# A change to a kernel

A Trainium2 kernel in Tile. Each change is traced through the code before it is run; then its result is given, and at the end why.

## The inputs

From the reference program:

~~~python
D_MODEL = 1024
BATCH = 1
SEQ = 512
DEPTH = 2
CHUNK = 64
N_B_LAYERS = DEPTH // 2
N_A_LAYERS = DEPTH - N_B_LAYERS
SSM_EXPAND = 2
SSM_D_INNER = SSM_EXPAND * D_MODEL
SSM_HEAD_DIM = 64
SSM_HEADS = SSM_D_INNER // SSM_HEAD_DIM
SSM_GROUPS = 8
SSM_HEADS_PER_GROUP = SSM_HEADS // SSM_GROUPS
SSM_STATE = 128
SSM_CONV = 4
SSM_CONV_DIM = SSM_D_INNER + 2 * SSM_GROUPS * SSM_STATE
SSM_IN_DIM = 2 * SSM_D_INNER + 2 * SSM_GROUPS * SSM_STATE + SSM_HEADS
SSD_CHUNK = CHUNK
DT_MIN = 0.001
DT_MAX = 0.1
DIFF_HEAD_DIM = 64
DIFF_V_DIM = 2 * DIFF_HEAD_DIM
DIFF_HEADS = D_MODEL // DIFF_V_DIM
DIFF_WIDTH = DIFF_HEADS * DIFF_V_DIM
KV_DIM = DIFF_HEADS * 2 * DIFF_HEAD_DIM + DIFF_WIDTH
Q_BLOCK = 128
ALIBI_MAX_EXP = 8.0
EPS = 1e-5
kernel_name = "yoco_mamba2_diffattn_alibi_trunk"
_drawn_inputs = setup_inputs
def setup_inputs(seed: int = 0) -> dict:
    key = jax.random.key(seed)
    ks = jax.random.split(key, 18)
    f32 = jnp.float32
    def nrm(k, shape, scale):
        return jax.random.normal(k, shape, f32) * scale
    def gain(k, shape):
        return 1.0 + 0.05 * jax.random.normal(k, shape, f32)
    x = jax.random.normal(ks[0], (BATCH, SEQ, D_MODEL), f32)
    a_norm_g = gain(ks[1], (N_A_LAYERS, D_MODEL))
    a_w_in = nrm(ks[2], (N_A_LAYERS, D_MODEL, SSM_IN_DIM), D_MODEL ** -0.5)
    a_conv_w = nrm(ks[3], (N_A_LAYERS, SSM_CONV, SSM_CONV_DIM), SSM_CONV ** -0.5)
    a_conv_b = nrm(ks[4], (N_A_LAYERS, SSM_CONV_DIM), 0.01)
    u = jax.random.uniform(ks[5], (N_A_LAYERS, SSM_HEADS), f32)
    dt0 = jnp.exp(u * (math.log(DT_MAX) - math.log(DT_MIN)) + math.log(DT_MIN))
    a_dt_bias = dt0 + jnp.log(-jnp.expm1(-dt0))
    a_a_log = jnp.log(jax.random.uniform(ks[6], (N_A_LAYERS, SSM_HEADS), f32, 1.0, 16.0))
    a_d_skip = gain(ks[7], (N_A_LAYERS, SSM_HEADS))
    a_gate_norm_g = gain(ks[8], (N_A_LAYERS, SSM_D_INNER))
    a_w_out = nrm(ks[9], (N_A_LAYERS, SSM_D_INNER, D_MODEL), SSM_D_INNER ** -0.5)
    kv_norm_g = gain(ks[10], (D_MODEL,))
    w_kv = nrm(ks[11], (D_MODEL, KV_DIM), D_MODEL ** -0.5)
    b_norm_g = gain(ks[12], (N_B_LAYERS, D_MODEL))
    b_w_in = nrm(ks[13], (N_B_LAYERS, D_MODEL, 2 * DIFF_WIDTH), D_MODEL ** -0.5)
    b_lambda = nrm(ks[14], (N_B_LAYERS, 4, DIFF_HEAD_DIM), 0.1)
    b_sub_g = gain(ks[15], (N_B_LAYERS, DIFF_V_DIM))
    b_w_out = nrm(ks[16], (N_B_LAYERS, DIFF_WIDTH, D_MODEL), DIFF_WIDTH ** -0.5)
    final_norm_g = gain(ks[17], (D_MODEL,))
    return {"x": x, "a_norm_g": a_norm_g, "a_w_in": a_w_in, "a_conv_w": a_conv_w,
            "a_conv_b": a_conv_b, "a_dt_bias": a_dt_bias, "a_a_log": a_a_log,
            "a_d_skip": a_d_skip, "a_gate_norm_g": a_gate_norm_g, "a_w_out": a_w_out,
            "kv_norm_g": kv_norm_g, "w_kv": w_kv, "b_norm_g": b_norm_g, "b_w_in": b_w_in,
            "b_lambda": b_lambda, "b_sub_g": b_sub_g, "b_w_out": b_w_out,
            "final_norm_g": final_norm_g}
def setup_inputs(seed=0):
    import zlib
    import numpy as np
    out = dict(_drawn_inputs(seed))
    spreads = {}
    factors = {'a_conv_b': 5.005, 'kv_norm_g': 3.068, 'b_norm_g': 3.04, 'b_sub_g': 4.391}
    for name, (base, spread) in spreads.items():
        noise = np.random.default_rng([zlib.crc32(name.encode()), seed]).standard_normal(out[name].shape)
        drawn = base * np.exp(spread * noise) if base else spread * noise
        out[name] = __import__('jax').numpy.asarray(drawn.astype(out[name].dtype))
    for name, factor in factors.items():
        out[name] = (out[name] * factor).astype(out[name].dtype)
    return out
~~~

## The kernel

This version passes the check below.

~~~python
import math
from contextlib import ExitStack
import concourse.bass as bass
import concourse.tile as tile
from concourse import mybir
from concourse.masks import make_identity
from concourse._compat import with_exitstack
F32 = mybir.dt.float32
F32R = mybir.dt.float32r
I32 = mybir.dt.int32
AF = mybir.ActivationFunctionType
ALU = mybir.AluOpType
AX = mybir.AxisListType
PSUM = bass.MemoryType.PSUM
P = 128
S = 512
D = 1024
NT = S // P
KD = D // P
G = 8
R = 4
HD = 64
H = 32
NQ = 4
DH = 8
EPS = 1e-5
LAM0 = 0.8 - 0.6 * math.exp(-0.3)
BIG = 1e30
ROOT2 = (1024.0 / 27.0) ** 2
ORDER_B = "v0 k0k1 q0t0 q1t1 k2k3 q2t2 v1 q3t3 k4k5 q4t4 v2 q5t5 k6k7 q6t6 b0 v3 q7t7 b1 c2 c3".split()
C_CW, C_CB, C_GA, C_GK, C_GB, C_GG, C_SG, C_DTB, C_AL = 0, 128, 160, 168, 176, 184, 200, 201, 202
N_PAR = 203
class Ordered:
    def __init__(self, tc, engine):
        self.tc, self.engine, self.on = tc, engine, False
    def __getattr__(self, name):
        op = getattr(self.engine, name)
        def call(*args, **kw):
            i = op(*args, **kw)
            if self.on:
                self.tc.keep_in_program_order(i)
            return i
        return call
@with_exitstack
def trunk(ctx, tc, x, x_t, par, w_dt, w_in, w_out, w_kvqg, w_bo, d_skip, lam_qk, fin_g, out):
    nc = tc.nc
    V, A, T = (Ordered(tc, e) for e in (nc.vector, nc.scalar, nc.tensor))
    GP = nc.gpsimd
    const = ctx.enter_context(tc.tile_pool(name="const", bufs=1))
    res = ctx.enter_context(tc.tile_pool(name="res", bufs=1))
    wp = ctx.enter_context(tc.tile_pool(name="wp", bufs=2))
    small = ctx.enter_context(tc.tile_pool(name="small", bufs=2))
    psum = ctx.enter_context(tc.tile_pool(name="psum", bufs=1, space=PSUM))
    def mm_bank(name):
        return psum.tile([P, 512], F32, tag="mm", name=name, bufs=4)
    turns = [0, 1]
    def ss_bank(name):
        turns[0] += 1
        tag = "mm" if turns[0] % turns[1] >= 3 else "ss"
        return psum.tile([P, 512], F32, tag=tag, name=name, bufs=3 if tag == "ss" else 4)
    def long_bank(name):
        return psum.tile([P, 512], F32, tag="long", name=name)
    order_a = "z0 g0 g1 z1 g2 g3 z2 g4 o0 g5 z3 g6 g7 o1 o2 o3".split()
    segs = []
    for it in order_a + ORDER_B:
        segs += [(it[0], int(it[1]) if len(it) == 2 else it, k) for k in range(2 if it[0] in "zgo" else 1)]
    prm = const.tile([P, N_PAR], F32, name="prm")
    nc.scalar.dma_start(prm[:], par)
    x_tok = res.tile([P, NT, D], F32, name="x_tok")
    ident = const.tile([P, P], F32, name="ident")
    make_identity(nc, ident)
    sg1 = const.tile([P, 1], F32, name="sg1")
    def source(seg):
        kind, a, b = seg
        if kind == "z":
            return w_in[a * 6 + b], [prm[:, C_GA + 4 * b + i:C_GA + 4 * b + i + 1] for i in range(4)]
        if kind == "g":
            return w_in[(a // 2) * 6 + 2 + (a % 2) * 2 + b], [prm[:, C_GA + 4 * b + i:C_GA + 4 * b + i + 1] for i in range(4)]
        if kind == "o":
            return w_out[a * 2 + b], [prm[:, C_GG + 4 * a + i:C_GG + 4 * a + i + 1] for i in range(4)]
        if kind in "bc":
            return w_bo[a], None
        name = f"v{a}" if kind == "v" else a
        at = C_GK if kind in "vk" else C_GB
        return w_kvqg[[i for i in ORDER_B if i[0] not in "bc"].index(name)], [prm[:, at + i:at + i + 1] for i in range(8)]
    ready = {}
    fetched = [0]
    def load(i):
        seg = segs[i]
        src, gains = source(seg)
        nk = 8 if seg[0] in "vkqt" else 4
        w = 2048 // nk
        raw = wp.tile([P, nk, w], F32, tag="raw", name=f"raw{i}", bufs=2)
        fetched[0] += 1
        def split():
            pool, tags = (bp, ("dec", "dec")) if seg == ("o", 3, 1) else (wp, ("whi", "wlo"))
            hi, lo = (pool.tile([P, nk, w], F32R, tag=tag, name=f"{n}{i}", bufs=2) for n, tag in zip(("whi", "wlo"), tags))
            ready[seg] = (hi, lo)
            def head(k):
                if gains:
                    A.activation(hi[:, k, :], raw[:, k, :], AF.Copy, scale=gains[k])
                else:
                    A.copy(hi[:, k, :], raw[:, k, :])
            def rest(k):
                if gains:
                    V.scalar_tensor_tensor(out=lo[:, k, :], in0=raw[:, k, :], scalar=gains[k],
                                           in1=hi[:, k, :].bitcast(F32), op0=ALU.mult, op1=ALU.subtract)
                else:
                    V.tensor_tensor(out=lo[:, k, :], in0=raw[:, k, :], in1=hi[:, k, :].bitcast(F32), op=ALU.subtract)
            return [(head, rest, k) for k in range(nk)]
        if i == 0:
            for k in range(nk):
                load_x(k)
                nc.sync.dma_start(raw[:, k, :], src[:, k * w:(k + 1) * w])
        else:
            nc.sync.dma_start(raw.rearrange("p k n -> p (k n)"), src)
        return split
    def lay(piece):
        head, rest, k = piece[:3]
        head(k)
        rest(k)
    def fetch(upto):
        while fetched[0] < min(upto, len(segs)):
            for piece in load(fetched[0])():
                lay(piece)
    def use(seg):
        fetch(segs.index(seg) + 3)
        return ready.pop(seg)
    loaded = {}
    pieces = []
    clock = [0]
    put_off = []
    def later(n, fn):
        put_off.append((clock[0] + n, fn))
    def flush():
        while put_off:
            put_off.sort(key=lambda e: e[0])
            put_off.pop(0)[1]()
    def use_b(seg, first=None, pace=None):
        i = segs.index(seg)
        while pieces:
            lay(pieces.pop(0))
        if i + 2 < len(segs) and fetched[0] == i + 2:
            loaded[i + 2] = load(i + 2)
        if seg == ("o", 3, 0):
            for piece in loaded.pop(i + 2)():
                lay(piece)
        if i + 1 in loaded:
            new = loaded.pop(i + 1)()
            pace = pace or 32 // len(new)
            pieces.extend(p + (pace if k else first or pace,) for k, p in enumerate(new))
        return ready.pop(seg)
    def paced(gen):
        at = 0
        for n in gen:
            at += n
            clock[0] += n
            put_off.sort(key=lambda e: e[0])
            while put_off and put_off[0][0] <= clock[0]:
                put_off.pop(0)[1]()
            if pieces and at >= pieces[0][3]:
                lay(pieces.pop(0))
                at = 0
            yield n
    def mm3(ps, lhs, rhs, first, last):
        (lh, ll), (rh, rl) = lhs, rhs
        T.matmul(ps, lhsT=lh, rhs=rh, start=first, stop=False)
        T.matmul(ps, lhsT=lh, rhs=rl, start=False, stop=False)
        T.matmul(ps, lhsT=ll, rhs=rh, start=False, stop=last)
    def rsqrt(v, n, tag, bufs=2):
        y = small.tile([P, n], F32, tag=f"{tag}_y", name=f"{tag}_y", bufs=bufs)
        c = small.tile([P, n], F32, tag=f"{tag}_c", name=f"{tag}_c", bufs=bufs)
        iy = small.tile([P, n], I32, tag=f"{tag}_i", name=f"{tag}_i", bufs=bufs)
        def vyy():
            if n == 1:
                V.scalar_tensor_tensor(out=c, in0=y, scalar=v, in1=y, op0=ALU.mult, op1=ALU.mult)
            else:
                V.tensor_tensor(out=c, in0=y, in1=v, op=ALU.mult)
                V.tensor_tensor(out=c, in0=c, in1=y, op=ALU.mult)
        V.tensor_scalar(out=iy, in0=v.bitcast(I32), scalar1=1, scalar2=None, op0=ALU.logical_shift_right)
        V.tensor_scalar(out=y.bitcast(I32), in0=iy, scalar1=-1.0, scalar2=float(0x5F3759DF - 2 ** 31), op0=ALU.mult, op1=ALU.add)
        vyy()
        V.scalar_tensor_tensor(out=c, in0=c, scalar=-10.0 / 3.0, in1=c, op0=ALU.add, op1=ALU.mult)
        V.scalar_tensor_tensor(out=y, in0=c, scalar=5.0, in1=y, op0=ALU.add, op1=ALU.mult)
        vyy()
        V.scalar_tensor_tensor(out=y, in0=c, scalar=-64.0 / 3.0, in1=y, op0=ALU.add, op1=ALU.mult)
        return y
    def root1(ss, vb, k, tag):
        s, y, c, nv = (small.tile([P, 1], F32, tag=f"{tag}_{i}", name=f"{tag}_{i}", bufs=2) for i in "sycn")
        A.activation(s, ss, AF.Sqrt, scale=k, bias=vb)
        def rest():
            V.tensor_scalar(out=nv, in0=ss, scalar1=-k, scalar2=vb, op0=ALU.mult, op1=ALU.subtract)
            V.reciprocal(y, s)
            V.tensor_scalar(out=c, in0=y, scalar1=nv, scalar2=y, op0=ALU.mult, op1=ALU.mult)
            V.tensor_scalar(out=y, in0=c, scalar1=3.0, scalar2=y, op0=ALU.add, op1=ALU.mult)
            return y
        return rest
    def run(gen):
        for _ in gen:
            pass
    done = set()
    dense = [None]
    def fill(n):
        for _ in range(n):
            next(dense[0], None)
    def until(key):
        while key not in done:
            next(dense[0], None)
    def squares(ss, t, sq=None):
        if sq is None:
            sq = small.tile([P, D], F32, tag="wide", name=f"sq{t}", bufs=2)
        A.activation(sq, x_tok[:, t, :], AF.Square, accum_out=ss[:, t:t + 1])
    def scales(tag, ss):
        V.tensor_scalar(out=ss, in0=ss, scalar1=ROOT2 / D, scalar2=ROOT2 * EPS, op0=ALU.mult, op1=ALU.add)
        col = res.tile([P, NT], F32, tag="r_col", name=f"{tag}r_col")
        V.tensor_copy(col, rsqrt(ss, NT, "y"))
        w = small.tile([P, NT + 1, P], F32, tag="wide", name=f"{tag}diag", bufs=2)
        GP.memset(w[:, NT], 1.0)
        for t in range(NT):
            GP.tensor_tensor(out=w[:, t], in0=ident, in1=col[:, t:t + 1].to_broadcast([P, P]), op=ALU.mult)
        ps = long_bank(f"{tag}ps_r")
        T.matmul(ps, lhsT=w[:, NT], rhs=w[:, 0:NT].rearrange("p t n -> p (t n)"), start=True, stop=True)
        row = res.tile([P, S], F32, tag="r_row", name=f"{tag}r_row")
        A.copy(row, ps)
        return col, row
    def turn_rows(tag, t, xn, hh, hl):
        for b in range(2):
            ps = ss_bank(f"{tag}tp{t}_{b}")
            for i in range(4):
                k = 4 * b + i
                T.transpose(ps[:, i * P:(i + 1) * P], xn[:, k * P:(k + 1) * P], ident)
            psv = ps.rearrange("p (k n) -> p k n", n=P)
            oh = hh[:, 4 * b:4 * b + 4, t * P:(t + 1) * P]
            A.copy(oh, psv)
            later(2, lambda b=b, psv=psv, oh=oh: V.tensor_tensor(out=hl[:, 4 * b:4 * b + 4, t * P:(t + 1) * P], in0=psv,
                                                                 in1=oh.bitcast(F32), op=ALU.subtract))
    def new_h(tag):
        return [res.tile([P, KD, S], F32R, tag=f"hT_{i}", name=f"{tag}_{i}") for i in ("hi", "lo")]
    def tok_mm(ps, t, b, w):
        tk = slice(t * P, (t + 1) * P)
        for k in range(4):
            kk = 4 * b + k
            mm3(ps, (hh[:, kk, tk], hl[:, kk, tk]), (w[0][:, k, :], w[1][:, k, :]), b == 0 and k == 0, b == 1 and k == 3)
            yield
    hh, hl = new_h("a")
    sctx = ExitStack()
    sm = sctx.enter_context(tc.tile_pool(name="setup", bufs=1))
    bctx = ExitStack()
    bp = bctx.enter_context(tc.tile_pool(name="bp", bufs=1))
    bp2 = bctx.enter_context(tc.tile_pool(name="bp2", bufs=2))
    zt = {}
    yT = {}
    conv_out = {}
    def z_out(j, t, ps):
        zs = bp2.tile([P, 512], F32, tag="zs", name=f"zs{j}_{t}", bufs=6)
        A.activation(zs, ps, AF.Silu, scale=r_col[:, t:t + 1])
        zt[j, t] = zs
    warm = ss_bank("warm")
    for i in range(24):
        T.transpose(warm[:, 0:P], ident, ident)
    xt = [bp2.tile([P, 2, S], F32, tag="yl", name=f"xt{i}", bufs=4) for i in range(4)]
    def load_x(k):
        nc.sync.dma_start(xt[k // 2][:, k % 2, :], x_t[:, k, :])
    def split_x(k):
        A.copy(hh[:, k, :], xt[k // 2][:, k % 2, :])
        V.tensor_tensor(out=hl[:, k, :], in0=xt[k // 2][:, k % 2, :], in1=hh[:, k, :].bitcast(F32), op=ALU.subtract)
    first = load(0)()
    wh, wl = ready.pop(("z", 0, 0))
    for k in range(4, KD):
        load_x(k)
    pz0 = [mm_bank(f"pz0_{t}") for t in range(NT)]
    V.on = A.on = True
    for k in range(4):
        split_x(k)
        lay(first[k])
    V.on = A.on = False
    for k in range(4):
        for t in range(NT):
            tk = slice(t * P, (t + 1) * P)
            mm3(pz0[t], (hh[:, k, tk], hl[:, k, tk]), (wh[:, k, :], wl[:, k, :]), k == 0, False)
    for k in range(4, KD):
        split_x(k)
    fetch(2)
    for t in range(NT):
        nc.sync.dma_start(x_tok[:, t, :], x[t * P:(t + 1) * P, :])
    ss = sm.tile([P, NT], F32, name="ass")
    for t in range(NT):
        squares(ss, t)
    r_col, r_row = scales("a", ss)
    V.tensor_scalar(out=sg1, in0=prm[:, C_SG:C_SG + 1], scalar1=0.5 * (1.0 - LAM0), scalar2=None, op0=ALU.mult)
    dtw_raw = sm.tile([P, KD, H], F32, name="dtw_raw")
    nc.sync.dma_start(dtw_raw[:], w_dt)
    dwh = bp2.tile([P, KD, NQ, H], F32R, tag="yh", name="dwh", bufs=4)
    dwl = bp2.tile([P, KD, NQ, H], F32R, tag="yl", name="dwl", bufs=4)
    for k in range(KD):
        src = dtw_raw[:, k, :].unsqueeze(1).to_broadcast([P, NQ, H])
        gk = prm[:, C_GA + k:C_GA + k + 1]
        A.activation(dwh[:, k], src, AF.Copy, scale=gk)
        V.scalar_tensor_tensor(out=dwl[:, k], in0=src, scalar=gk, in1=dwh[:, k].bitcast(F32), op0=ALU.mult, op1=ALU.subtract)
    ps_dt = ss_bank("ps_dt")
    for k in range(KD):
        mm3(ps_dt, (dwh[:, k].rearrange("p c h -> p (c h)"), dwl[:, k].rearrange("p c h -> p (c h)")),
            (hh[:, k, :], hl[:, k, :]), k == 0, k == KD - 1)
    pre = sm.tile([P, P], F32, name="pre")
    for c in range(NQ):
        sl = slice(c * H, (c + 1) * H)
        V.tensor_tensor(out=pre[sl, :], in0=ps_dt[sl, c * P:(c + 1) * P], in1=r_row[sl, c * P:(c + 1) * P], op=ALU.mult)
    V.tensor_scalar(out=pre, in0=pre, scalar1=prm[:, C_DTB:C_DTB + 1], scalar2=None, op0=ALU.add)
    e1 = sm.tile([P, P], F32, name="e1")
    A.activation(e1, pre, AF.Abs)
    A.activation(e1, e1, AF.Exp, scale=-1.0)
    q1 = sm.tile([P, P], F32, name="q1")
    V.tensor_scalar(out=q1, in0=e1, scalar1=2.0, scalar2=None, op0=ALU.add)
    V.reciprocal(q1, q1)
    V.tensor_tensor(out=q1, in0=q1, in1=e1, op=ALU.mult)
    q2 = sm.tile([P, P], F32, name="q2")
    V.tensor_tensor(out=q2, in0=q1, in1=q1, op=ALU.mult)
    pl = sm.tile([P, P], F32, name="pl")
    V.tensor_scalar(out=pl, in0=q2, scalar1=2.0 / 17.0, scalar2=None, op0=ALU.mult)
    for m in (15, 13, 11, 9, 7, 5, 3):
        V.scalar_tensor_tensor(out=pl, in0=pl, scalar=2.0 / m, in1=q2, op0=ALU.add, op1=ALU.mult)
    V.scalar_tensor_tensor(out=pl, in0=pl, scalar=2.0, in1=q1, op0=ALU.add, op1=ALU.mult)
    dtp = sm.tile([P, P], F32, name="dtp")
    V.scalar_tensor_tensor(out=dtp, in0=pre, scalar=0.0, in1=pl, op0=ALU.max, op1=ALU.add)
    ea = sm.tile([P, 1], F32, name="ea")
    A.activation(ea, prm[:, C_AL:C_AL + 1], AF.Exp)
    adt = sm.tile([P, P], F32, name="adt")
    V.tensor_scalar(out=adt, in0=dtp, scalar1=ea, scalar2=-1.0, op0=ALU.mult, op1=ALU.mult)
    ones = sm.tile([P, P], F32, name="ones")
    GP.memset(ones, 1.0)
    acs = sm.tile([P, P], F32, name="acs")
    V.tensor_tensor_scan(out=acs, data0=ones, data1=adt, initial=0.0, op0=ALU.mult, op1=ALU.add)
    acs_d = tc.dram_tile([H, NQ, P], F32, name="acs_d")
    for c in range(NQ):
        nc.sync.dma_start(acs_d[:, c, :], acs[c * H:(c + 1) * H, :])
    toe = sm.tile([P, P], F32, name="toe")
    A.activation(toe, acs, AF.Exp, scale=-1.0, bias=acs[:, P - 1:P])
    dsk = const.tile([P, H], F32, name="dsk")
    nc.scalar.dma_start(dsk[:], d_skip.partition_broadcast(P))
    w0 = use(("z", 0, 1))
    for t in range(NT):
        run(tok_mm(pz0[t], t, 1, w0))
        z_out(0, t, pz0[t])
    ps_tt = ss_bank("ps_tt")
    for i, src in enumerate((dtp, acs, toe)):
        T.transpose(ps_tt[:, i * P:(i + 1) * P], src, ident)
    tok = const.tile([P, 4, NQ, H], F32, name="tok")
    V.tensor_copy(tok[:, 0:3].rearrange("p a c h -> p (a c h)"), ps_tt[:, 0:3 * P])
    A.activation(tok[:, 3], tok[:, 1], AF.Exp)
    dt_tok, acs_tok, toe_tok, eacs_tok = (tok[:, i] for i in range(4))
    def z_proj(j):
        pz = [mm_bank(f"pz{j}_{t}") for t in range(NT)]
        for b in range(2):
            w = use(("z", j, b))
            for t in range(NT):
                yield from tok_mm(pz[t], t, b, w)
                if b:
                    z_out(j, t, pz[t])
    def conv(ps, ft, name, bufs):
        xc = bp2.tile([P, S], F32, tag=f"xc_{name}", name=f"xc{ft}", bufs=bufs)
        cw = [prm[:, C_CW + 4 * ft + k:C_CW + 4 * ft + k + 1] for k in range(4)]
        u = small.tile([P, S], F32, tag="wide", name=f"u{ft}", bufs=2)
        V.tensor_tensor(out=u, in0=ps, in1=r_row, op=ALU.mult)
        A.activation(xc, u, AF.Identity, scale=cw[3], bias=prm[:, C_CB + ft:C_CB + ft + 1])
        for k in (2, 1, 0):
            d = 3 - k
            V.scalar_tensor_tensor(out=xc[:, d:], in0=u[:, :S - d], scalar=cw[k], in1=xc[:, d:], op0=ALU.mult, op1=ALU.add)
        A.activation(xc, xc, AF.Silu)
        return xc
    def group_proj(g):
        pg = [mm_bank(f"pg{g}_{i}") for i in range(4)]
        fts = [(16 + g, "b", 1), (24 + g, "c", 2), (2 * g, "x0", 1), (2 * g + 1, "x1", 1)]
        outs = []
        for b in range(2):
            wh, wl = use(("g", g, b))
            for i in range(4):
                cs = slice(i * P, (i + 1) * P)
                for k in range(4):
                    kk = 4 * b + k
                    mm3(pg[i], (wh[:, k, cs], wl[:, k, cs]), (hh[:, kk, :], hl[:, kk, :]),
                        b == 0 and k == 0, b == 1 and k == 3)
                    yield
                if b:
                    outs.append(conv(pg[i], *fts[i]))
        conv_out[g] = outs
    def out_mm(po, j, t, w):
        tk = slice(t * P, (t + 1) * P)
        for k in range(4):
            yh, yl = yT[2 * j + k // 2]
            mm3(po, (yh[:, k % 2, tk], yl[:, k % 2, tk]), (w[0][:, k, :], w[1][:, k, :]), k == 0, k == 3)
            yield
    def out_proj(j):
        for n in range(2 if j < 3 else 1):
            w = (use if j < 3 else use_b)(("o", j, n))
            ns = slice(n * 512, (n + 1) * 512)
            for t in range(NT):
                po = mm_bank(f"po{j}_{n}_{t}")
                yield from out_mm(po, j, t, w)
                V.tensor_tensor(out=x_tok[:, t, ns], in0=po, in1=x_tok[:, t, ns], op=ALU.add)
                if j == 3:
                    sq = small.tile([P, S], F32, tag="wide", name=f"sq3_{t}", bufs=2)
                    A.activation(sq, x_tok[:, t, ns], AF.Square, accum_out=bss[:, 0, t:t + 1])
    def stream_a():
        for it in order_a[1:]:
            j = int(it[1])
            yield from {"z": z_proj, "g": group_proj, "o": out_proj}[it[0]](j)
            done.add(it)
        while True:
            yield
    bss = small.tile([P, 2, NT], F32, name="bss", bufs=1)
    decs = {}
    def decays(j):
        for g in (2 * j, 2 * j + 1):
            hs = slice(R * g, R * g + R)
            dec = bp.tile([P, R, NQ, P], F32, tag="dec", name=f"dec{g}", bufs=2)
            nc.sync.dma_start(dec.rearrange("p h c l -> p (h c l)"),
                                acs_d[hs].rearrange("h c l -> (h c l)").partition_broadcast(P))
            een = small.tile([P, R, 2], F32, tag="een", name=f"een{g}")
            GP.tensor_copy(een, dec[:, :, 1:3, P - 1])
            for h in range(R):
                GP.tensor_tensor(out=dec[:, h], in0=dec[:, h], in1=acs_tok[:, :, R * g + h].unsqueeze(2).to_broadcast([P, NQ, P]), op=ALU.subtract)
                GP.affine_select(out=dec[:, h], in_=dec[:, h], compare_op=ALU.is_ge, fill=-BIG, base=0,
                                 pattern=[[0, NQ], [1, P]], channel_multiplier=-1)
            decs[g] = (dec, een)
        for g in (2 * j, 2 * j + 1):
            dec, een = decs[g]
            A.activation(een, een, AF.Exp)
            for h in range(0, R, 2):
                A.activation(dec[:, h:h + 2], dec[:, h:h + 2], AF.Exp)
    def ssd(g):
        bc, cc, x0, x1 = conv_out.pop(g)
        xc = (x0, x1)
        dec, een = decs.pop(g)
        hs = slice(R * g, R * g + R)
        pcb = long_bank(f"pcb{g}")
        for c in range(NQ):
            cs = slice(c * P, (c + 1) * P)
            T.matmul(pcb[:, cs], lhsT=bc[:, cs], rhs=cc[:, cs], start=True, stop=True)
        pbt = ss_bank(f"pbt{g}")
        for c in range(3):
            T.transpose(pbt[:, c * P:(c + 1) * P], bc[:, c * P:(c + 1) * P], ident)
        bt = bp.tile([P, 3, P], F32, tag="bt", name=f"bt{g}")
        A.copy(bt.rearrange("p c n -> p (c n)"), pbt[:, 0:3 * P])
        xdt = bp.tile([P, NQ, R, HD], F32, tag="xdt", name=f"xdt{g}")
        dx = bp.tile([P, NQ, R, HD], F32, tag="dx", name=f"dx{g}")
        for j in range(2):
            pxt = ss_bank(f"pxt{g}_{j}")
            for c in range(NQ):
                T.transpose(pxt[:, c * P:(c + 1) * P], xc[j][:, c * P:(c + 1) * P], ident)
            pv = pxt.rearrange("p (c h e) -> p c h e", h=2, e=HD)
            h2 = slice(R * g + 2 * j, R * g + 2 * j + 2)
            V.tensor_tensor(out=xdt[:, :, 2 * j:2 * j + 2, :], in0=pv, in1=dt_tok[:, :, h2].unsqueeze(3).to_broadcast([P, NQ, 2, HD]), op=ALU.mult)
            V.tensor_tensor(out=dx[:, :, 2 * j:2 * j + 2, :], in0=pv,
                            in1=dsk[:, h2].unsqueeze(1).unsqueeze(3).to_broadcast([P, NQ, 2, HD]), op=ALU.mult)
        xe = bp.tile([P, 3, R, HD], F32, tag="xe", name=f"xe{g}")
        for c in range(3):
            GP.tensor_tensor(out=xe[:, c], in0=xdt[:, c], in1=toe_tok[:, c, hs].unsqueeze(2).to_broadcast([P, R, HD]), op=ALU.mult)
        for h in range(R):
            V.tensor_tensor(out=dec[:, h], in0=dec[:, h], in1=pcb.rearrange("p (c l) -> p c l", l=P), op=ALU.mult)
        hst = bp.tile([P, 3, R, HD], F32, tag="hst", name=f"hst{g}")
        hsf = hst.rearrange("p c h e -> p c (h e)")
        psA = ss_bank(f"psA{g}")
        for c in range(2):
            T.matmul(psA[:, c * 256:(c + 1) * 256], lhsT=bt[:, c, :], rhs=xe[:, c].rearrange("p h e -> p (h e)"), start=True, stop=True)
        A.copy(hsf[:, 0], psA[:, 0:256])
        GP.tensor_tensor(out=hst[:, 1], in0=hst[:, 0], in1=een[:, :, 0:1].to_broadcast([P, R, HD]), op=ALU.mult)
        V.tensor_tensor(out=hsf[:, 1], in0=psA[:, 256:512], in1=hsf[:, 1], op=ALU.add)
        psB = ss_bank(f"psB{g}")
        T.matmul(psB[:, 0:256], lhsT=bt[:, 2, :], rhs=xe[:, 2].rearrange("p h e -> p (h e)"), start=True, stop=True)
        GP.tensor_tensor(out=hst[:, 2], in0=hst[:, 1], in1=een[:, :, 1:2].to_broadcast([P, R, HD]), op=ALU.mult)
        V.tensor_tensor(out=hsf[:, 2], in0=psB[:, 0:256], in1=hsf[:, 2], op=ALU.add)
        ss4 = small.tile([P, NQ], F32, tag="ss4", name=f"ss4{g}")
        tmp = bp.tile([P, NQ, R, HD], F32, tag="tmp", name=f"tmp{g}")
        pyd = []
        for q in range(2):
            pyd.append(ss_bank(f"pyd{g}_{q}"))
            for c in (2 * q, 2 * q + 1):
                for h in range(R):
                    o = (c % 2) * 256 + h * HD
                    T.matmul(pyd[q][:, o:o + HD], lhsT=dec[:, h, c, :], rhs=xdt[:, c, h, :], start=True, stop=True)
            dq = dx[:, 2 * q:2 * q + 2].rearrange("p c h e -> p c (h e)")
            V.tensor_tensor(out=dq, in0=pyd[q].rearrange("p (c e) -> p c e", c=2), in1=dq, op=ALU.add)
        if g % 2 and g < G - 1:
            decays((g + 1) // 2)
        po1 = ss_bank(f"po1{g}")
        T.matmul(po1[:, 256:512], lhsT=cc[:, P:2 * P], rhs=hsf[:, 0], start=True, stop=True)
        po2 = ss_bank(f"po2{g}")
        for c in (2, 3):
            T.matmul(po2[:, (c - 2) * 256:(c - 1) * 256], lhsT=cc[:, c * P:(c + 1) * P], rhs=hsf[:, c - 1], start=True, stop=True)
        V.tensor_tensor(out=tmp[:, 1], in0=po1[:, 256:512].rearrange("p (h e) -> p h e", e=HD),
                        in1=eacs_tok[:, 1, hs].unsqueeze(2).to_broadcast([P, R, HD]), op=ALU.mult)
        V.tensor_tensor(out=tmp[:, 2:4], in0=po2.rearrange("p (c h e) -> p c h e", h=R, e=HD),
                        in1=eacs_tok[:, 2:4, hs].unsqueeze(3).to_broadcast([P, 2, R, HD]), op=ALU.mult)
        zo = (g % 2) * 256
        u = dx.rearrange("p c h e -> p c (h e)")
        tm = tmp.rearrange("p c h e -> p c (h e)")
        for c in range(NQ):
            if c:
                GP.tensor_tensor(out=u[:, c], in0=u[:, c], in1=tm[:, c], op=ALU.add)
            V.tensor_tensor(out=u[:, c], in0=u[:, c], in1=zt[g // 2, c][:, zo:zo + 256], op=ALU.mult)
            A.activation(tm[:, c], u[:, c], AF.Square, accum_out=ss4[:, c:c + 1])
        v4 = small.tile([P, NQ], F32, tag="v4", name=f"v4{g}")
        V.tensor_scalar(out=v4, in0=ss4, scalar1=ROOT2 / 256.0, scalar2=ROOT2 * EPS, op0=ALU.mult, op1=ALU.add)
        r4 = rsqrt(v4, NQ, "y")
        for c in range(NQ):
            A.activation(tm[:, c], u[:, c], AF.Copy, scale=r4[:, c:c + 1])
        yh = bp2.tile([P, 2, S], F32R, tag="yh", name=f"yh{g}", bufs=4)
        yl = bp2.tile([P, 2, S], F32R, tag="yl", name=f"yl{g}", bufs=4)
        for j in range(2):
            pyt = ss_bank(f"pyt{g}_{j}")
            for c in range(NQ):
                T.transpose(pyt[:, c * P:(c + 1) * P], tm[:, c, j * P:(j + 1) * P], ident)
            A.copy(yh[:, j, :], pyt)
            V.tensor_tensor(out=yl[:, j, :], in0=pyt, in1=yh[:, j, :].bitcast(F32), op=ALU.subtract)
        yT[g] = (yh, yl)
    decays(0)
    dense[0] = stream_a()
    for g in range(G):
        until(f"g{g}")
        ssd(g)
    until("o3")
    hh, hl = new_h("b")
    done.clear()
    xn = {}
    def row_norm(t, po):
        y = x_tok[:, t, 512:D]
        def square():
            xn[t] = small.tile([P, D], F32, tag="wide", name=f"xn{t}", bufs=2)
            A.activation(xn[t][:, 512:D], y, AF.Square, accum_out=bss[:, 1, t:t + 1])
            rest = root1(bss[:, 1, t:t + 1], bss[:, 0, t:t + 1], 4.0 / D, "b")
            later(3, lambda: root(rest))
        def root(rest):
            r = rest()
            later(2, lambda: A.activation(xn[t], x_tok[:, t], AF.Copy, scale=r))
        later(1, lambda: V.tensor_tensor(out=y, in0=po, in1=y, op=ALU.add))
        later(3, square)
    def last_rows():
        w = use_b(("o", 3, 1), pace=2)
        for t in range(NT):
            po = mm_bank(f"po3_1_{t}")
            for _ in out_mm(po, 3, t, w):
                yield 2
            row_norm(t, po)
    due = [0.0]
    def beside(n):
        due[0] += n
        while due[0] > 0:
            due[0] -= next(dense[0], due[0])
    T.on = V.on = A.on = True
    later(9, lambda: V.tensor_scalar(out=bss[:, 0], in0=bss[:, 0], scalar1=4.0 / D, scalar2=4.0 * EPS, op0=ALU.mult, op1=ALU.add))
    dense[0] = paced(last_rows())
    beside(24)
    turn_rows("b", 0, xn[0], hh, hl)
    run(dense[0])
    turn_rows("b", 1, xn[1], hh, hl)
    bctx.close()
    sctx.close()
    turns[:] = [0, 4]
    cp = ctx.enter_context(tc.tile_pool(name="cp", bufs=1))
    cp2 = ctx.enter_context(tc.tile_pool(name="cp2", bufs=2))
    v_sb = cp.tile([P, NT, D], F32, name="v_sb")
    def v_proj(n):
        wh, wl = use_b(("v", n, 0), *((18, 2) if n == 0 else ()))
        cs = slice(n * 256, (n + 1) * 256)
        for t in range(NT):
            pv = mm_bank(f"pv{n}_{t}")
            tk = slice(t * P, (t + 1) * P)
            for k in range(KD):
                mm3(pv[:, 0:256], (hh[:, k, tk], hl[:, k, tk]), (wh[:, k, :], wl[:, k, :]), k == 0, k == KD - 1)
                yield 1
            A.copy(v_sb[:, t, cs], pv[:, 0:256])
    q_lo = [cp.tile([P, 2, S], F32R, name=f"q_lo{i}") for i in range(2)]
    kT, qT, gT, oT = {}, {}, {}, {}
    def feat_proj(pair):
        wh, wl = use_b((pair[0], pair, 0))
        for i in range(2):
            kind, h = pair[2 * i], int(pair[2 * i + 1])
            pf = mm_bank(f"p{kind}{h}")
            cs = slice(i * P, (i + 1) * P)
            for k in range(KD):
                mm3(pf, (wh[:, k, cs], wl[:, k, cs]), (hh[:, k, :], hl[:, k, :]), k == 0, k == KD - 1)
                yield 2
            if kind == "t":
                th = small.tile([P, S], F32, tag="wide", name=f"th{h}", bufs=2)
                A.activation(th, pf, AF.Tanh, scale=0.5)
                gt = cp2.tile([P, S], F32, tag="gt", name=f"gt{h}", bufs=3)
                V.scalar_tensor_tensor(out=gt, in0=th, scalar=1.0, in1=pf, op0=ALU.add, op1=ALU.mult)
                gT[h] = gt
            else:
                two = cp2.tile([P, 2, S], F32R, tag=f"{kind}2", name=f"{kind}2_{h}", bufs=4 if kind == "k" else 2)
                for m in range(2):
                    own, far = slice(64 * m, 64 * m + 64), slice(64 - 64 * m, 128 - 64 * m)
                    A.copy(two[own, m, :], pf[own, :])
                    if kind == "q":
                        A.copy(two[far, m, :], pf[own, :])
                    V.tensor_tensor(out=two[far, m, :] if kind == "k" else q_lo[h % 2][own, m, :], in0=pf[own, :],
                                    in1=two[own, m, :].bitcast(F32), op=ALU.subtract)
                (kT if kind == "k" else qT)[h] = two
            done.add(f"{kind}{h}")
    def bo_mm(pb, w, h, t, n):
        oh, ol = oT[h]
        tk = slice(t * P, (t + 1) * P)
        k = h % 2
        mm3(pb, (oh[:, tk], ol[:, tk]), (w[0][:, 2 * k + n, :], w[1][:, 2 * k + n, :]), k == 0, k == 1)
    def b_out(p):
        w = use_b(("b", p, 0))
        for t in range(NT):
            for n in range(2):
                ns = slice(n * 512, (n + 1) * 512)
                pb = mm_bank(f"pb{p}_{t}_{n}")
                for k in range(2):
                    bo_mm(pb, w, 2 * p + k, t, n)
                    yield 2
                V.tensor_tensor(out=x_tok[:, t, ns], in0=pb, in1=x_tok[:, t, ns], op=ALU.add)
    def stream_b():
        for it in ORDER_B:
            if it[0] == "c":
                yield from rows()
                return
            yield from b_out(int(it[1])) if it[0] == "b" else v_proj(int(it[1])) if it[0] == "v" else feat_proj(it)
            done.add(it)
    st = {}
    def scores(h, t):
        if t == 0:
            bias = cp2.tile([P, S], F32, tag="bias", name=f"bias{h}")
            V.tensor_scalar(out=bias, in0=dist, scalar1=-(2.0 ** (2 - h)), scalar2=None, op0=ALU.mult)
            st[h] = (bias, small.tile([P, 2, NT], F32, tag="mx", name=f"mx{h}"),
                     small.tile([P, 2, NT], F32, tag="sums", name=f"sums{h}"), [],
                     small.tile([P, NT], F32, tag="ratio", name=f"ratio{h}"), long_bank(f"po{h}"), [],
                     cp2.tile([P, NT, P], F32, tag="on", name=f"on{h}", bufs=2),
                     small.tile([P, NT], F32, tag="o_ss", name=f"o_ss{h}"))
        bias, mx, sums, s = st[h][0:4]
        k2, q2, ql = kT[h], qT[h], q_lo[h % 2]
        n = (t + 1) * P
        tq = slice(t * P, (t + 1) * P)
        s.append([cp2.tile([P, S], F32, tag=f"s{i}", name=f"s{h}_{t}_{i}", bufs=2) for i in range(2)])
        for i in range(2):
            ps = ss_bank(f"sc{h}_{t}_{i}")
            T.matmul(ps[:, :n], lhsT=q2[:, i, tq], rhs=k2[:, i, :n], start=True, stop=False)
            T.matmul(ps[:, :n], lhsT=ql[:, i, tq], rhs=k2[:, i, :n], start=False, stop=True)
            so = s[t][i][:, :n]
            V.tensor_tensor_reduce(out=so, in0=ps[:, :n], in1=bias[:, S - n:], scale=-0.125, scalar=3e38,
                                   op0=ALU.add, op1=ALU.min, accum_out=mx[:, i, t:t + 1])
            A.activation(so, so, AF.Exp, scale=-1.0, bias=mx[:, i, t:t + 1], accum_out=sums[:, i, t:t + 1])
    def turn(h, t):
        sums, s, c, po, wT = st[h][2:7]
        n = (t + 1) * P
        ct = c[:, t:t + 1]
        V.reciprocal(ct, sums[:, 1, t:t + 1])
        V.scalar_tensor_tensor(out=ct, in0=ct, scalar=nlam, in1=sums[:, 0, t:t + 1], op0=ALU.mult, op1=ALU.mult)
        w = s[t][0][:, :n]
        V.scalar_tensor_tensor(out=w, in0=s[t][1][:, :n], scalar=ct, in1=w, op0=ALU.mult, op1=ALU.add)
        pt = ss_bank(f"pt{h}_{t}")
        for b in range(t + 1):
            T.transpose(pt[:, b * P:(b + 1) * P], w[:, b * P:(b + 1) * P], ident)
        wT.append(cp2.tile([P, S], F32, tag="wT", name=f"wT{h}_{t}"))
        A.copy(wT[t][:, :n], pt[:, :n])
    def values(h, t):
        po, wT, on, ss = st[h][5:9]
        for b in range(t + 1):
            T.matmul(po[:, t * P:(t + 1) * P], lhsT=wT[t][:, b * P:(b + 1) * P], rhs=v_sb[:, b, h * P:(h + 1) * P], start=b == 0, stop=b == t)
        A.copy(on[:, t], po[:, t * P:(t + 1) * P])
        sq = cp2.tile([P, P], F32, tag="sq", name=f"sq{h}_{t}")
        A.activation(sq, on[:, t], AF.Square, accum_out=ss[:, t:t + 1])
    def norm_tile(h, t, beside_root=lambda: None):
        sums = st[h][2]
        po, wT, on, ss = st[h][5:9]
        vb = small.tile([P, 1], F32, tag="vb", name=f"vb{h}_{t}", bufs=2)
        V.tensor_scalar(out=vb, in0=sums[:, 0, t:t + 1], scalar1=4.0 * EPS, scalar2=sums[:, 0, t:t + 1], op0=ALU.mult, op1=ALU.mult)
        rest = root1(ss[:, t:t + 1], vb, 4.0 / P, "o1")
        beside_root()
        r = rest()
        A.activation(on[:, t], on[:, t], AF.Copy, scale=r)
    def norm_head(h, a=0, b=NT):
        sums = st[h][2]
        po, wT, on, ss = st[h][5:9]
        tag = "o" if b - a == NT else f"o{b - a}_"
        v = small.tile([P, b - a], F32, tag=f"{tag}_v", name=f"o_v{h}_{a}", bufs=2 if b - a == NT else 1)
        V.scalar_tensor_tensor(out=v, in0=sums[:, 0, a:b], scalar=ROOT2 * EPS, in1=sums[:, 0, a:b], op0=ALU.mult, op1=ALU.mult)
        V.scalar_tensor_tensor(out=v, in0=ss[:, a:b], scalar=ROOT2 / P, in1=v, op0=ALU.mult, op1=ALU.add)
        r = rsqrt(v, b - a, tag, 2 if b - a == NT else 1)
        V.tensor_tensor(out=on[:, a:b], in0=on[:, a:b], in1=r.unsqueeze(2).to_broadcast([P, b - a, P]), op=ALU.mult)
    def gate_head(h, a=0, b=NT):
        on = st[h][7]
        pt = ss_bank(f"pot{h}_{a}")
        cs = slice(a * P, b * P)
        for t in range(a, b):
            T.transpose(pt[:, t * P:(t + 1) * P], on[:, t, :], ident)
        if a == 0:
            oT[h] = [cp2.tile([P, S], F32R, tag=f"o{i}", name=f"o{i}{h}", bufs=4) for i in "hl"]
        oh, ol = oT[h]
        og = pt if b - a < NT else cp2.tile([P, S], F32, tag="og", name=f"og{h}_{a}", bufs=1)
        V.scalar_tensor_tensor(out=og[:, cs], in0=pt[:, cs], scalar=sg1[:, 0:1], in1=gT[h][:, cs], op0=ALU.mult, op1=ALU.mult)
        A.copy(oh[:, cs], og[:, cs])
        V.tensor_tensor(out=ol[:, cs], in0=og[:, cs], in1=oh[:, cs].bitcast(F32), op=ALU.subtract)
    dense[0] = paced(stream_b())
    due[0] = 0.0
    beside(8)
    turn_rows("b", 2, xn[2], hh, hl)
    beside(8)
    turn_rows("b", 3, xn[3], hh, hl)
    beside(16)
    flush()
    disti = cp2.tile([P, S], I32, tag="og", name="disti", bufs=1)
    GP.iota(disti, pattern=[[-1, S]], base=S - P, channel_multiplier=1)
    dist = cp.tile([P, S], F32, name="dist")
    V.tensor_copy(dist, disti)
    A.activation(dist, dist, AF.Abs)
    GP.memset(dist[0:64, S - 64:S], BIG)
    for i in range(2):
        for m in range(2):
            GP.memset(q_lo[i][64 - 64 * m:128 - 64 * m, m, :].bitcast(F32), 0.0)
    lq = cp2.tile([P, 4, 64], F32, tag="gt", name="lq", bufs=3)
    nc.sync.dma_start(lq.rearrange("p a d -> p (a d)"), lam_qk.rearrange("a d -> (a d)").partition_broadcast(P))
    lqv = lq.rearrange("p (a b) d -> p a b d", b=2)
    lp = lqv[:, :, 0]
    V.tensor_tensor(out=lp, in0=lqv[:, :, 0], in1=lqv[:, :, 1], op=ALU.mult)
    ls = small.tile([P, 2], F32, name="ls", bufs=1)
    V.reduce_sum(ls, lp, axis=AX.X)
    A.activation(ls, ls, AF.Exp)
    nlam = small.tile([P, 1], F32, name="nlam", bufs=1)
    V.scalar_tensor_tensor(out=nlam, in0=ls[:, 1:2], scalar=-LAM0, in1=ls[:, 0:1], op0=ALU.add, op1=ALU.subtract)
    V.on = A.on = False
    ot = []
    fss = small.tile([P, NT, 2], F32, tag="f_ss", name="fss", bufs=1)
    def rows():
        ws = {0: use_b(("c", 2, 0), 1, 2)}
        pb = {}
        for t, n, hs in ((0, 0, (4, 5)), (1, 0, (4, 5)), (0, 1, (4, 5)), (1, 1, (4, 5)),
                         (2, 0, (4, 5)), (0, 0, (6,)), (1, 0, (6,)), (0, 1, (6,)), (1, 1, (6,)), (2, 0, (6,)),
                         (0, 0, (7,)), (0, 1, (7,)), (1, 0, (7,)), (1, 1, (7,)),
                         (2, 1, (4, 5, 6)), (3, 0, (4, 5, 6)), (2, 0, (7,)), (2, 1, (7,)),
                         (3, 1, (4, 5, 6)), (3, 0, (7,)), (3, 1, (7,))):
            if n not in ws:
                ws[n] = use_b(("c", 3, 0))
            if (t, n) not in pb:
                pb[t, n] = (ss_bank if (t, n) == (2, 0) else mm_bank)(f"pc{t}_{n}")
            tk = slice(t * P, (t + 1) * P)
            for h in hs:
                oh, ol = oT[h]
                mm3(pb[t, n], (oh[:, tk], ol[:, tk]), (ws[n][0][:, h - 4, :], ws[n][1][:, h - 4, :]), h == 4, h == 7)
                yield 2
            if hs == (7,):
                add(t, n, pb[t, n])
    def half(t, n):
        hs = slice(n * 512, (n + 1) * 512)
        return x_tok[:, t, hs], fg[:, hs], ot[t][:, hs], out[t * P:(t + 1) * P, hs]
    def add(t, n, ps):
        y, f, o, dst = half(t, n)
        V.tensor_tensor(out=y, in0=ps, in1=y, op=ALU.add)
        A.activation(ps, y, AF.Square, accum_out=fss[:, t, n:n + 1])
    def last_root(t):
        vb = small.tile([P, 1], F32, tag="vb", name=f"fvb{t}", bufs=2)
        V.tensor_scalar(out=vb, in0=fss[:, t, 0:1], scalar1=4.0 / D, scalar2=4.0 * EPS, op0=ALU.mult, op1=ALU.add)
        return root1(fss[:, t, 1:2], vb, 4.0 / D, "f")
    def scale(t, n, r):
        y, f, o, dst = half(t, n)
        A.activation(o, y, AF.Copy, scale=r)
        GP.tensor_tensor(out=o, in0=o, in1=f, op=ALU.mult)
        nc.sync.dma_start(dst, o)
    def scale_v(t, n, r):
        y, f, o, dst = half(t, n)
        V.scalar_tensor_tensor(out=o, in0=y, scalar=r, in1=f, op0=ALU.mult, op1=ALU.mult)
        nc.sync.dma_start(dst, o)
    until("q0t0")
    due[0] = 0.0
    last = None
    for h in range(DH):
        for t in range(NT):
            share = (13.0, 15.3, 17.6, 19.35)[t]
            if (h, t) == (DH - 1, 2):
                break
            scores(h, t)
            beside(share / 3)
            if h > 1 and t == 0:
                gate_head(h - 2)
            if last:
                turn(*last)
            beside(share * 2 / 3)
            if last:
                values(*last)
                if t == 0:
                    norm_head(h - 1)
            last = h, t
    h = DH - 1
    turns[:] = [0, 1]
    fg = res.tile([P, D], F32, tag="hT_lo", name="fg")
    nc.sync.dma_start(fg[:], fin_g.partition_broadcast(P))
    scores(h, 2)
    beside(6)
    gate_head(h - 1)
    turn(h, 1)
    beside(4)
    values(h, 1)
    norm_head(h, 0, 2)
    beside(7.6)
    scores(h, 3)
    ot += [cp2.tile([P, D], F32, tag="k2", name=f"ot{t}", bufs=4) for t in range(NT)]
    beside(2)
    gate_head(h, 0, 2)
    turn(h, 2)
    idle = small.tile([P, 1], F32, name="idle", bufs=1)
    A.on = True
    A.activation(idle, st[h][2][:, 0, 0:1], AF.Sqrt)
    A.on = False
    beside(6)
    values(h, 2)
    norm_tile(h, 2)
    beside(7.4)
    A.on = True
    turn(h, 3)
    beside(4)
    gate_head(h, 2, 3)
    r0 = last_root(0)()
    scale(0, 0, r0)
    scale(0, 1, r0)
    rest1 = last_root(1)
    values(h, 3)
    r1 = rest1()
    norm_tile(h, 3, lambda: scale(1, 0, r1))
    scale(1, 1, r1)
    beside(12)
    V.on = True
    rest2 = last_root(2)
    gate_head(h, 3, 4)
    r2 = rest2()
    scale_v(2, 0, r2)
    scale_v(2, 1, r2)
    run(dense[0])
    rest3 = last_root(3)
    y, f, o, dst = half(3, 0)
    V.tensor_tensor(out=o, in0=y, in1=f, op=ALU.mult)
    r3 = rest3()
    A.activation(o, o, AF.Copy, scale=r3)
    nc.sync.dma_start(dst, o)
    scale_v(3, 1, r3)
def kernel(x, a_norm_g, a_w_in, a_conv_w, a_conv_b, a_dt_bias, a_a_log, a_d_skip, a_gate_norm_g,
           a_w_out, kv_norm_g, w_kv, b_norm_g, b_w_in, b_lambda, b_sub_g, b_w_out, final_norm_g):
    import numpy as np
    import concourse.bacc as bacc
    from concourse.bass_utils import run_bass_kernel_spmd
    def rows(v):
        return np.asarray(v).reshape(-1, P).T
    def blocks(w, kt=4, cols=512):
        w = np.asarray(w)
        k, n = w.shape
        return w.reshape(k // (kt * P), kt, P, n // cols, cols).transpose(3, 0, 2, 1, 4).reshape(-1, P, kt * cols)
    def pairs(w):
        return w.reshape(-1, 2, P, 1024).transpose(0, 2, 1, 3).reshape(-1, P, 2048)
    wo = np.asarray(a_w_out)[0]
    w = np.asarray(a_w_in)[0]
    zw, xw, bw, cw, dw = np.split(w, [2048, 4096, 5120, 6144], axis=1)
    parts = []
    for j in range(4):
        parts.append(zw[:, 512 * j:512 * j + 512])
        for g in (2 * j, 2 * j + 1):
            parts += [bw[:, P * g:P * g + P], cw[:, P * g:P * g + P], xw[:, 256 * g:256 * g + 256]]
    conv = np.asarray(a_conv_w)[0].reshape(4, 32, P).transpose(2, 1, 0).reshape(P, 128)
    par = np.concatenate([
        conv, rows(np.asarray(a_conv_b)[0]), rows(np.asarray(a_norm_g)[0]), rows(kv_norm_g), rows(np.asarray(b_norm_g)[0]),
        rows(np.asarray(a_gate_norm_g)[0]), rows(np.asarray(b_sub_g)[0]),
        np.tile(np.asarray(a_dt_bias)[0], 4)[:, None], np.tile(np.asarray(a_a_log)[0], 4)[:, None],
    ], axis=1)
    kv, qg = np.asarray(w_kv), np.asarray(b_w_in)[0]
    cols = {
        "k": lambda h: kv[:, P * h:P * h + P],
        "v": lambda j: kv[:, D + 256 * j:D + 256 * j + 256],
        "q": lambda h: qg[:, P * h:P * h + P],
        "t": lambda h: qg[:, D + P * h:D + P * h + P],
    }
    arrays = {
        "x": np.asarray(x)[0],
        "x_t": np.asarray(x)[0].T.reshape(KD, P, S).transpose(1, 0, 2),
        "par": par,
        "w_dt": dw.reshape(KD, P, H).transpose(1, 0, 2),
        "w_in": blocks(np.concatenate(parts, axis=1)),
        "w_out": np.concatenate([blocks(wo[512 * j:512 * j + 512]) for j in range(4)]),
        "w_kvqg": np.concatenate([blocks(np.concatenate([cols[it[i]](int(it[i + 1])) for i in range(0, len(it), 2)], axis=1), 8, 256)
                                  for it in ORDER_B if it[0] not in "bc"]),
        "w_bo": np.concatenate([pairs(np.asarray(b_w_out)[0, :512]), blocks(np.asarray(b_w_out)[0, 512:])]),
        "d_skip": np.asarray(a_d_skip)[0],
        "lam_qk": np.asarray(b_lambda)[0],
        "fin_g": np.asarray(final_norm_g),
    }
    arrays = {f"in_{k}": np.ascontiguousarray(v) for k, v in arrays.items()}
    nc = bacc.Bacc("TRN2", target_bir_lowering=False, num_devices=1)
    args = [nc.dram_tensor(k, v.shape, mybir.dt.from_np(v.dtype), kind="ExternalInput").ap() for k, v in arrays.items()]
    o = nc.dram_tensor("out", (S, D), F32, kind="ExternalOutput").ap()
    with tile.TileContext(nc, schedule_with_timeline_sim=True) as tc:
        trunk(tc, *args, o)
    r = run_bass_kernel_spmd(nc, [arrays], core_ids=[0])
    return r.results[0]["out"].reshape(1, S, D)
~~~

## The check

Each version is built for the chip and then run in the instruction-level simulator with its race detector on. The run must end, and the outputs must be finite and agree with the reference within bounds. A version can fail by a data race, a semaphore race, a deadlock, NaN or inf, wrong values, a read of memory that it has not written, or a refusal by the build. The simulator fills memory that was never written with NaN and refuses most reads of bytes that still belong to an earlier tile. Tile gives a tile its slot at its first write; tiles of one tag take their slots in the order in which the code first writes them, while other ready work may be reordered; a deadlock over slots is found when the kernel is built.

## Change 1, to the kernel above

~~~diff
--- before.py
+++ after.py
@@ -359,7 +359,7 @@
     def conv(ps, ft, name, bufs):
         xc = bp2.tile([P, S], F32, tag=f"xc_{name}", name=f"xc{ft}", bufs=bufs)
         cw = [prm[:, C_CW + 4 * ft + k:C_CW + 4 * ft + k + 1] for k in range(4)]
-        u = small.tile([P, S], F32, tag="wide", name=f"u{ft}", bufs=2)
+        u = ps
         V.tensor_tensor(out=u, in0=ps, in1=r_row, op=ALU.mult)
         A.activation(xc, u, AF.Identity, scale=cw[3], bias=prm[:, C_CB + ft:C_CB + ft + 1])
         for k in (2, 1, 0):
@@ -662,14 +662,14 @@
         A.copy(on[:, t], po[:, t * P:(t + 1) * P])
         sq = cp2.tile([P, P], F32, tag="sq", name=f"sq{h}_{t}")
         A.activation(sq, on[:, t], AF.Square, accum_out=ss[:, t:t + 1])
-    def norm_tile(h, t, beside_root=lambda: None):
+    def norm_eps(h, t):
         sums = st[h][2]
-        po, wT, on, ss = st[h][5:9]
         vb = small.tile([P, 1], F32, tag="vb", name=f"vb{h}_{t}", bufs=2)
         V.tensor_scalar(out=vb, in0=sums[:, 0, t:t + 1], scalar1=4.0 * EPS, scalar2=sums[:, 0, t:t + 1], op0=ALU.mult, op1=ALU.mult)
-        rest = root1(ss[:, t:t + 1], vb, 4.0 / P, "o1")
-        beside_root()
-        r = rest()
+        return vb
+    def norm_tile(h, t):
+        on, ss = st[h][7:9]
+        r = root1(ss[:, t:t + 1], norm_eps(h, t), 4.0 / P, "o1")()
         A.activation(on[:, t], on[:, t], AF.Copy, scale=r)
     def norm_head(h, a=0, b=NT):
         sums = st[h][2]
@@ -680,7 +680,7 @@
         V.scalar_tensor_tensor(out=v, in0=ss[:, a:b], scalar=ROOT2 / P, in1=v, op0=ALU.mult, op1=ALU.add)
         r = rsqrt(v, b - a, tag, 2 if b - a == NT else 1)
         V.tensor_tensor(out=on[:, a:b], in0=on[:, a:b], in1=r.unsqueeze(2).to_broadcast([P, b - a, P]), op=ALU.mult)
-    def gate_head(h, a=0, b=NT):
+    def gate_head(h, a=0, b=NT, between=lambda: None):
         on = st[h][7]
         pt = ss_bank(f"pot{h}_{a}")
         cs = slice(a * P, b * P)
@@ -692,6 +692,7 @@
         og = pt if b - a < NT else cp2.tile([P, S], F32, tag="og", name=f"og{h}_{a}", bufs=1)
         V.scalar_tensor_tensor(out=og[:, cs], in0=pt[:, cs], scalar=sg1[:, 0:1], in1=gT[h][:, cs], op0=ALU.mult, op1=ALU.mult)
         A.copy(oh[:, cs], og[:, cs])
+        between()
         V.tensor_tensor(out=ol[:, cs], in0=og[:, cs], in1=oh[:, cs].bitcast(F32), op=ALU.subtract)
     dense[0] = paced(stream_b())
     due[0] = 0.0
@@ -723,13 +724,13 @@
     V.on = A.on = False
     ot = []
     fss = small.tile([P, NT, 2], F32, tag="f_ss", name="fss", bufs=1)
+    pb = {}
     def rows():
         ws = {0: use_b(("c", 2, 0), 1, 2)}
-        pb = {}
         for t, n, hs in ((0, 0, (4, 5)), (1, 0, (4, 5)), (0, 1, (4, 5)), (1, 1, (4, 5)),
                          (2, 0, (4, 5)), (0, 0, (6,)), (1, 0, (6,)), (0, 1, (6,)), (1, 1, (6,)), (2, 0, (6,)),
                          (0, 0, (7,)), (0, 1, (7,)), (1, 0, (7,)), (1, 1, (7,)),
-                         (2, 1, (4, 5, 6)), (3, 0, (4, 5, 6)), (2, 0, (7,)), (2, 1, (7,)),
+                         (2, 1, (4, 5, 6)), (2, 0, (7,)), (2, 1, (7,)), (3, 0, (4, 5, 6)),
                          (3, 1, (4, 5, 6)), (3, 0, (7,)), (3, 1, (7,))):
             if n not in ws:
                 ws[n] = use_b(("c", 3, 0))
@@ -740,15 +741,15 @@
                 oh, ol = oT[h]
                 mm3(pb[t, n], (oh[:, tk], ol[:, tk]), (ws[n][0][:, h - 4, :], ws[n][1][:, h - 4, :]), h == 4, h == 7)
                 yield 2
-            if hs == (7,):
-                add(t, n, pb[t, n])
+            if hs == (7,) and t < 2:
+                add(t, n)
     def half(t, n):
         hs = slice(n * 512, (n + 1) * 512)
         return x_tok[:, t, hs], fg[:, hs], ot[t][:, hs], out[t * P:(t + 1) * P, hs]
-    def add(t, n, ps):
+    def add(t, n):
         y, f, o, dst = half(t, n)
-        V.tensor_tensor(out=y, in0=ps, in1=y, op=ALU.add)
-        A.activation(ps, y, AF.Square, accum_out=fss[:, t, n:n + 1])
+        V.tensor_tensor(out=y, in0=pb[t, n], in1=y, op=ALU.add)
+        A.activation(pb[t, n], y, AF.Square, accum_out=fss[:, t, n:n + 1])
     def last_root(t):
         vb = small.tile([P, 1], F32, tag="vb", name=f"fvb{t}", bufs=2)
         V.tensor_scalar(out=vb, in0=fss[:, t, 0:1], scalar1=4.0 / D, scalar2=4.0 * EPS, op0=ALU.mult, op1=ALU.add)
@@ -807,26 +808,34 @@
     values(h, 2)
     norm_tile(h, 2)
     beside(7.4)
-    A.on = True
+    A.on = V.on = True
     turn(h, 3)
-    beside(4)
+    beside(2)
     gate_head(h, 2, 3)
-    r0 = last_root(0)()
+    beside(2)
+    rest0 = last_root(0)
+    vb = norm_eps(h, 3)
+    values(h, 3)
+    r0 = rest0()
+    rest = root1(st[h][8][:, 3:4], vb, 4.0 / P, "o1")
     scale(0, 0, r0)
+    rest1 = last_root(1)
+    A.activation(st[h][7][:, 3], st[h][7][:, 3], AF.Copy, scale=rest())
     scale(0, 1, r0)
-    rest1 = last_root(1)
-    values(h, 3)
+    beside(6)
+    add(2, 0)
     r1 = rest1()
-    norm_tile(h, 3, lambda: scale(1, 0, r1))
+    beside(6)
+    gate_head(h, 3, 4, between=lambda: add(2, 1))
+    rest2 = last_root(2)
+    scale(1, 0, r1)
     scale(1, 1, r1)
-    beside(12)
-    V.on = True
-    rest2 = last_root(2)
-    gate_head(h, 3, 4)
     r2 = rest2()
     scale_v(2, 0, r2)
+    run(dense[0])
+    add(3, 0)
+    add(3, 1)
     scale_v(2, 1, r2)
-    run(dense[0])
     rest3 = last_root(3)
     y, f, o, dst = half(3, 0)
     V.tensor_tensor(out=o, in0=y, in1=f, op=ALU.mult)
~~~

### Trace

1. The diff in order.
- `conv`: `u` becomes the PSUM bank `ps` (tag "mm") instead of a "wide" SBUF tile.
- `norm_tile` is split into `norm_eps` (a "vb" tile) and a root.
- `gate_head` gains `between`, run after `A.copy(oh…)`.
- `pb` moves to `trunk` scope.
- The `rows` table moves (2,0,7) and (2,1,7) ahead of (3,0,456), and `add` runs inside `rows` only for t < 2.
- `add` looks up `pb[t, n]`.
- The tail is reordered and `V.on` turns on earlier. It touches tags vb, f_s/y/c/n, o1_*, ss, mm, long and k2.

2. Is `conv` legal in PSUM? `V.tensor_tensor(out=u, in0=ps, in1=r_row)` has one PSUM input and an fp32 output at the same addresses, so nothing is shifted. Each tap reads `in0=u[:, :S - d]` (PSUM) and `in1=xc[:, d:]` (SBUF). The Trainium skill's PSUM page allows VectorE one PSUM tensor input and 4-byte writes, and both limits hold. The accumulation group has ended, since its last `mm3` has b == 1 and k == 3 before `conv` is called. ScalarE reads the bank in the Identity activation, and each tap needs the `xc` that activation wrote, so the two engines do not meet on the bank.

3. Can the longer hold on an mm bank close a slot cycle? `pg` is now released only after the taps, and these need `xc_b`, `xc_x0` and `xc_x1` (bufs 1) and `xc_c` (bufs 2). For g = 1, the slots need the bc, x0 and x1 reads of `ssd(0)`, which is emitted before `conv` of g1 and uses only ss and long banks.

The hard cases are yh4 and yh6 (bufs 4). yh4 waits for o0, which follows g4. The banks of o0 wait for pg4, pg4 waits for `xc` read by `ssd(3)`, and `ssd(3)` does not need o0. yh6 waits for o1, which follows g7. The banks of o1 wait for pg7, which needs only the pcb, pbt and pxt reads of `ssd(6)`. Those come before yh6, and cc7 takes the slot of cc5. `ssd(5)` needs yh1, released by o0. No cycle appears. Removing the `u` tiles only relieves "wide".

4. Where does the dense stream stand in the tail? After `until("q0t0")` fifteen items of 32 units remain, 480 in all, and the `until` overshoots by 2. The loop gives 7 × 65.25 + 28.3 = 485.05, so the position is 488 and `rows` has yielded 4 times. The cumulative yields of the new table are:
- (0,0),(1,0),(0,1),(1,1),(2,0) with heads 4,5: 10
- the five head-6 entries: 15
- (0,0,7) 16, (0,1,7) 17, (1,0,7) 18, (1,1,7) 19
- (2,1,456) 22, (2,0,7) 23, (2,1,7) 24
- (3,0,456) 27, (3,1,456) 30, (3,0,7) 31, (3,1,7) 32.

The calls 6, 4, 7.6, 2, 6, 7.4 reach yields 7, 9, 13, 14, 17, 21. Head 6 starts at yield 11, after `gate_head(6)` at 7. Head 7 starts at 16, after `gate_head(h, 0, 2)` at 14.

5. Is `oT[7]` written before the moved matmuls read it? After `turn(h, 3)`, `beside(2)` goes to position 524, yield 22, which is (2,1,6) and uses head 6 only. Then `gate_head(h, 2, 3)` writes columns 256:384. The next `beside(2)` reaches 23, (2,0,7), which reads those columns. The order is right with one yield to spare. (3,0,7) and (3,1,7) are yields 31 and 32. The next `beside(6)` reaches 26 and the one after it 29, so both remain for `run(dense[0])`, which follows `gate_head(h, 3, 4)`.

6. Does every deferred `add` find a finished bank? `add(2, 0)` comes at yield 26, and its bank ended at 23. `add(2, 1)` runs in `between` at yield 29, and its bank ended at 24. `add(3, 0)` and `add(3, 1)` follow the full run. `add` for t < 2 fires on resumption: the last, `add(1, 1)`, is emitted when yield 20 is requested, so `last_root(0)` and `last_root(1)` read written `fss`. `last_root(2)` follows both t = 2 adds, and `last_root(3)` both t = 3 adds. Each (t, n) is added exactly once.

7. Do the banks suffice? mm has 4: pc0_0, pc1_0, pc0_1 and pc1_1 are all released by yield 20. pc2_1, pc3_0 and pc3_1 then take three of the four, even though pc2_1 is held until `between`. ss has 3: `turns` is `[0, 1]`, so every `ss_bank` takes "ss". pc2_0 sits in one until `add(2, 0)`, while sc7_3_0, sc7_3_1, pot7_0, pt7_2, pt7_3 and pot7_2 pass through the other two, each with its last reader emitted before the next needs the slot. pot7_3 comes after pc2_0 is released. Every group has its own bank, so `start` at h == 4 clears no open group.

8. The vb tag has 2 buffers. The first writes run fvb0, vb7_3, fvb1. Is fvb0 dead by then? `r0 = rest0()` is emitted before `last_root(1)`, and it holds the last read of fvb0. vb7_3 stays live in the other slot until `rest()`, which comes after the write of fvb1 but does not block it. fvb2 follows both `rest()` and `rest1()`. fvb3 follows `rest2()`.

9. The f_* tags have 2 buffers. y2 replaces y0, whose readers `scale(0, 0)` and `scale(0, 1)` come earlier. y3 replaces y1, read by `scale(1, 0)` and `scale(1, 1)`, both before `rest3()`. s2 replaces s0, read by the reciprocal in `rest0()`. The o1_* tags hold tiles for 7_2 and 7_3 only.

10. Can the ordering of V and A deadlock? T has stayed on, and now V and A are both on. Every slot release found in steps 7 to 9 and every operand producer comes earlier in the code, so the code's own order satisfies all edges. In `A.activation(…, scale=rest())` Python emits the vector work of `rest()` first. That root reads `st[h][8][:, 3:4]`, written by the Square in `values(h, 3)` just above, and its bias comes from `sums`, written in `scores(h, 3)`.

11. Names: `st[h][7:9]` unpacks to `on, ss`, the last two of nine entries. `b_out` binds its own local `pb` and `bo_mm` takes it as a parameter, so the outer `pb` reaches only `rows` and `add`. `ot` is filled before yield 16's add calls `half`. The ot tiles on tag k2 are first written at `scale(0, 0)`, after the last `scores`, and in order 0, 1, 2, 3. In `gate_head`, `between` touches pc2_1, not `og` or `ol`, and `ol` is written before (3,0,7).

12. Weighing. The arithmetic is unchanged and each partial result is still consumed once. The riskiest new access is (2,0,7) reading `oT[7]` columns 256:384, closed by `gate_head(h, 2, 3)` standing before the second `beside(2)`. Next is the longer hold of the pg banks, closed by `ssd(g)` reading `xc` before it needs yh. The forecast is a pass. What doubt remains lies in the scheduler's slot choices in the first phase.

Verdict before the run: it passes the check (chance of passing: 89 in 100).

### Result

The version passed the check.

## Why change 1 passed

A near version read memory that it had not written, or went out of bounds:

~~~text
RuntimeError: Attempt to read data for sbuf tensor oh7_6627 (id: 665) accessed memory that's potentially conflicting with
  - oh3_5755 (line 690, id: 556)
~~~

From that version to this one:

~~~diff
--- before.py
+++ after.py
@@ -811,6 +811,7 @@
     A.on = V.on = True
     turn(h, 3)
-    beside(4)
+    beside(2)
     gate_head(h, 2, 3)
+    beside(2)
     rest0 = last_root(0)
     vb = norm_eps(h, 3)
~~~

The tightest place is the moved table entry `(2, 0, (7,))`, yield 23 of `rows`, which reads columns 256:384 of head 7's pair. `gate_head(h, 2, 3)` writes them. At `turn(h, 3)` the stream stands at yield 21. The first `beside(2)` brings it to 22, `(2, 1)` with head 6; the gate follows; the second `beside(2)` emits yield 23.

The near version had `beside(4)` before the gate, so yield 23 read columns not yet written. Its message names a read of `oh7_6627` conflicting with `oh3_5755`: tag `oh` (`tag=f"o{i}"`) has `bufs=4`, so head 7 takes head 3's slot, and the unwritten columns still belonged to `oh3`. The message does not name the matmul; the (2, 0, 7) product is the likely reader. The kernel before the change also had `beside(4)`, but its table put `(3, 0, (4, 5, 6))` first, so yield 23 read head 4.

The rule, that most reads of bytes that still belong to an earlier tile are refused, comes from the check's text and the message. Program order on one engine cannot supply a producer that the code emits later.

On a chip. No chip run of this version is shown, and a pass in the simulator leaves that open.

The trace in hindsight. The forecast was right. Step 5 decided it, on step 4's counts; both recount: 522.05 rounds up to 524 (yield 22), 524.05 to 526 (yield 23), then 26 and 29. One false phrase stands in step 5, "with one yield to spare": the read is the very next yield, so 22 is the last safe position and none is spare, as the near version shows. Steps 6 to 9 recount correctly: the adds at 26 and 29 follow banks ended at 23 and 24, and the ss, vb and f_* slots are released first. The build and run settle the doubt left in step 12 about slot choices in the first phase. No step rested on left-out lines.

To carry over. When a table of interleaved work is reordered, recount the generator's position at each `beside` call and check that every tile column is written by code emitted before the yield that reads it. A rotating slot with part of its columns unwritten still holds the earlier tile.
